# A change to a kernel

A Trainium2 kernel in Tile. Each change is traced through the code before it is run; then its result is given, and at the end why.

## The inputs

From the reference program:

~~~python
D_MODEL = 1024
BATCH = 1
SEQ = 512
DEPTH = 1
HEAD_DIM = 64
NSA_HEADS = D_MODEL // (2 * HEAD_DIM)
NSA_KV_GROUPS = max(1, NSA_HEADS // 4)
NSA_HPG = NSA_HEADS // NSA_KV_GROUPS
NSA_CMP_LEN = 32
NSA_CMP_STRIDE = 16
NSA_CMP_HID = 128
NSA_SEL_BLOCK = 64
NSA_SEL_TOP = 16
NSA_WINDOW = 512
NSA_Q_CHUNK = 64
MOBA_HEADS = D_MODEL // (2 * HEAD_DIM)
MOBA_BLOCK = 256
MOBA_TOP = 3
MOBA_Q_CHUNK = 32
N_EXPERTS = 32
TOP_K = 4
D_FF = 1024
SWIGLU_LIMIT = 7.0
SWIGLU_ALPHA = 1.702
MOE_BLOCK = 128
EPS = 1e-6
NEG = -1e30
FORCE_SCORE = 1e4
NSA_W = NSA_HEADS * HEAD_DIM
NSA_KV_W = NSA_KV_GROUPS * HEAD_DIM
MOBA_W = MOBA_HEADS * HEAD_DIM
MIX_W = NSA_W + MOBA_W
IN_WIDTHS = (NSA_W, NSA_KV_W, NSA_KV_W, NSA_KV_W, NSA_KV_W, NSA_KV_W, NSA_KV_W,
             3 * NSA_HEADS, MOBA_W, MOBA_W, MOBA_W)
IN_W = sum(IN_WIDTHS)
kernel_name = 'hybrid_nsa_moba_moe_block'
_gather_blocks = jax.vmap(jax.vmap(lambda blocks, idx: blocks[idx]))
_drawn_inputs = setup_inputs
def setup_inputs(seed: int = 0) -> dict:
    key = jax.random.key(seed)
    ks = jax.random.split(key, 21)
    n = jax.random.normal
    f32 = jnp.float32
    D = D_MODEL
    return {
        'x': n(ks[0], (BATCH, SEQ, D), f32),
        'c': n(ks[1], (BATCH, D), f32),
        'ada_w': n(ks[2], (DEPTH, D, 6 * D), f32) * (0.5 * D ** -0.5),
        'ada_b': n(ks[3], (DEPTH, 6 * D), f32) * 0.01,
        'ln1_g': 1.0 + 0.01 * n(ks[4], (DEPTH, D), f32),
        'ln2_g': 1.0 + 0.01 * n(ks[5], (DEPTH, D), f32),
        'w_in': n(ks[6], (DEPTH, D, IN_W), f32) * D ** -0.5,
        'nsa_q_gain': 1.0 + 0.01 * n(ks[7], (DEPTH, HEAD_DIM), f32),
        'nsa_k_gain': 1.0 + 0.01 * n(ks[8], (DEPTH, HEAD_DIM), f32),
        'nsa_cmp_pos': 0.1 * n(ks[9], (DEPTH, 2, NSA_CMP_LEN, HEAD_DIM), f32),
        'nsa_cmp_w1': n(ks[10], (DEPTH, 2, NSA_CMP_LEN * HEAD_DIM, NSA_CMP_HID), f32) * (NSA_CMP_LEN * HEAD_DIM) ** -0.5,
        'nsa_cmp_w2': n(ks[11], (DEPTH, 2, NSA_CMP_HID, HEAD_DIM), f32) * NSA_CMP_HID ** -0.5,
        'moba_q_gain': 1.0 + 0.01 * n(ks[12], (DEPTH, HEAD_DIM), f32),
        'moba_k_gain': 1.0 + 0.01 * n(ks[13], (DEPTH, HEAD_DIM), f32),
        'w_out': n(ks[14], (DEPTH, MIX_W, D), f32) * MIX_W ** -0.5,
        'router_w': n(ks[15], (DEPTH, D, N_EXPERTS), f32) * D ** -0.5,
        'router_b': 0.01 * n(ks[16], (DEPTH, N_EXPERTS), f32),
        'exp_w1': n(ks[17], (DEPTH, N_EXPERTS, D, 2 * D_FF), f32) * D ** -0.5,
        'exp_b1': 0.01 * n(ks[18], (DEPTH, N_EXPERTS, 2 * D_FF), f32),
        'exp_w2': n(ks[19], (DEPTH, N_EXPERTS, D_FF, D), f32) * D_FF ** -0.5,
        'exp_b2': 0.01 * n(ks[20], (DEPTH, N_EXPERTS, D), f32),
    }
def setup_inputs(seed=0):
    import zlib
    import numpy as np
    out = dict(_drawn_inputs(seed))
    spreads = {}
    factors = {'ada_b': 3.58,
     'ln1_g': 8.0,
     'ln2_g': 4.694,
     'nsa_q_gain': 8.0,
     'nsa_k_gain': 8.0,
     'nsa_cmp_pos': 4.675,
     'moba_q_gain': 8.0,
     'moba_k_gain': 8.0,
     'router_b': 4.72,
     'exp_b1': 24.57,
     'exp_b2': 64.0}
    for name, (base, spread) in spreads.items():
        noise = np.random.default_rng([zlib.crc32(name.encode()), seed]).standard_normal(out[name].shape)
        drawn = base * np.exp(spread * noise) if base else spread * noise
        out[name] = jnp.asarray(drawn.astype(out[name].dtype))
    for name, factor in factors.items():
        out[name] = (out[name] * factor).astype(out[name].dtype)
    return out
~~~

## The kernel

This version passes the check below. Parts that the changes do not touch are left out, as marked.

~~~python
# ... lines 1 to 3 stand in the diff
from concourse import mybir
from concourse.masks import make_identity
from concourse._compat import with_exitstack
F32 = mybir.dt.float32
F32R = mybir.dt.float32r
BF = mybir.dt.bfloat16
I32 = mybir.dt.int32
AF = mybir.ActivationFunctionType
ALU = mybir.AluOpType
AX = mybir.AxisListType
PSUM = bass.MemoryType.PSUM
P = 128
S = 512
NT = S // P
D = 1024
KD = D // P
DH = 64
NE = 32
FF = 1024
NCMP = 31
# ... lines 24 to 29 stand in the diff
                 exp_b1, exp_w2, exp_b2, out, dbg=None):
    nc = tc.nc
    dbg = dbg or {}
    V, A, G, T = nc.vector, nc.scalar, nc.gpsimd, nc.tensor
    def dump(name, src):
        if name in dbg:
            nc.sync.dma_start(dbg[name], src)
    cst = ctx.enter_context(tc.tile_pool(name="cst", bufs=1))
    rawp = ctx.enter_context(tc.tile_pool(name="rawp", bufs=RAW_BUFS))
    def load_raw(src_aps, name):
        r = rawp.tile([P, 2048], F32, tag="raw", name=name)
# ... lines 41 to 54 stand in the diff
        T.matmul(o, lhi, rhi, start=start, stop=False)
        T.matmul(o, lhi, rlo, start=False, stop=False)
        T.matmul(o, llo, rhi, start=False, stop=stop)
    ident = cst.tile([P, P], F32, name="ident")
    make_identity(nc, ident)
    mhalf = cst.tile([P, 32], F32, name="mhalf")
    G.memset(mhalf, -0.5)
    piota = cst.tile([P, 1], F32, name="piota")
    G.iota(piota, pattern=[[0, 1]], base=0, channel_multiplier=1, allow_small_or_imprecise_dtypes=True)
    siota = cst.tile([P, P], F32, name="siota")
    G.iota(siota, pattern=[[1, P]], base=0, channel_multiplier=0, allow_small_or_imprecise_dtypes=True)
    g2row = cst.tile([P, D], F32, name="g2row")
    def rsqrt(o, ssum, inv_n, tmp):
        p, n = ssum.shape
        V.tensor_scalar(tmp, ssum, inv_n, EPS, op0=ALU.mult, op1=ALU.add)
        G.tensor_tensor(o, tmp, mhalf[:p, :n], op=ALU.pow)
    right = ctx.enter_context(ExitStack())
    rows = right.enter_context(tc.tile_pool(name="rows", bufs=1, side="right"))
    g1row = rows.tile([P, D], F32, name="g1row")
    a2row = rows.tile([P, D], F32, name="a2row")
    sh2row = rows.tile([P, D], F32, name="sh2row")
    left = ctx.enter_context(ExitStack())
    attc = left.enter_context(tc.tile_pool(name="attc", bufs=1))
    gains = attc.tile([P, 4], F32, name="gains")
# ... lines 79 to 81 left out
    dtile = attc.tile([P, 512], F32, name="dtile")
    G.iota(dtile, pattern=[[8, 512]], base=-8 * 384, channel_multiplier=-8, allow_small_or_imprecise_dtypes=True)
    G.affine_select(dtile, dtile, pattern=[[-1, 512]], base=384, channel_multiplier=1,
                    compare_op=ALU.is_ge, fill=NEG)
    dcmp = attc.tile([P, NT, 32], F32, name="dcmp")
    G.iota(dcmp, pattern=[[-1024, NT], [128, 32]], base=124, channel_multiplier=-8,
           allow_small_or_imprecise_dtypes=True)
    G.affine_select(dcmp, dcmp, pattern=[[128, NT], [-16, 32]], base=-31, channel_multiplier=1,
                    compare_op=ALU.is_ge, fill=NEG)
    valid0 = attc.tile([P, 1], F32, name="valid0")
    V.tensor_scalar(valid0, piota, 31.0, None, op0=ALU.is_ge)
    gq = attc.tile([P, 8], F32, name="gq")
# ... lines 94 to 99 left out
    for j in range(4):
        for s in range(2):
            G.memset(slope[:, j, s, :], 0.125 * 2.0 ** -(j + 4 * s + 1))
    zpool = left.enter_context(tc.tile_pool(name="zpool", bufs=1))
    qnT = zpool.tile([P, 4, S], F32, name="qnT")
    qmT = zpool.tile([P, 4, S], F32, name="qmT")
    kmT = zpool.tile([P, 4, S], F32, name="kmT")
# ... lines 107 to 109 left out
    vmob = zpool.tile([P, NT, 512], F32, name="vmob")
    gate3 = zpool.tile([P, NT, 24], F32, name="gate3")
    kcT = zpool.tile([P, 64], F32, name="kcT")
    vcpad = zpool.tile([P, 2, 4, 64], F32, name="vcpad")
    with ExitStack() as zc:
# ... lines 115 to 122 stand in the diff
        V.tensor_scalar(ce, ccol, -80.0, None, op0=ALU.max)
        A.activation(ce, ce, AF.Exp, scale=-1.0)
        V.tensor_scalar(ce, ce, 1.0, None, op0=ALU.add)
        V.reciprocal(ce, ce)
        cond = hp.tile([P, KD], F32, name="cond")
        V.tensor_mul(cond, ccol, ce)
        ln1c = hp.tile([P, KD], F32, name="ln1c")
        nc.scalar.dma_start(ln1c, ln1_g[0].rearrange("(k p) -> p k", p=P))
        selcol = hp.tile([P, 1], F32, name="selcol")
        V.memset(selcol, 0.0)
        for j in range(4):
            V.memset(selcol[32 * j:32 * j + 1], 1.0)
        badd = hp.tile([P, 512], F32, name="badd")
        G.memset(badd, 0.0)
        def ada_chunk(n):
            rr = []
            for kk in range(2):
                def aps(r, kk=kk):
                    return [(r.rearrange("p (k f) -> p k f", k=4),
                             ada_w[0, 512 * kk:512 * kk + 512, 512 * n:512 * n + 512]
                             .rearrange("(k p) f -> p k f", p=P))]
                rr.append(load_raw(aps, f"ada{n}_{kk}"))
            nc.scalar.dma_start(badd[0:1, :], ada_b[0:1, 512 * n:512 * n + 512])
            pm = psm.tile([P, 512], F32, tag="psm", name="pada")
            for kk in range(2):
                for j in range(4):
                    T.matmul(pm[32 * j:32 * j + 32, :],
                             cond[:, 4 * kk + j:4 * kk + j + 1].to_broadcast([P, 32]),
                             rr[kk][:, 512 * j:512 * j + 512], start=(kk == 0), stop=(kk == 1))
            am = hw.tile([P, 512], F32, tag="am", name="am")
            V.tensor_add(am, pm, badd)
            return am
# ... lines 155 to 214 stand in the diff
            return z
        def headnorm(ps, nh):
            sq = hw.tile([P, 512], F32, tag="hsq", name="hsq")
            ssh = hw.tile([P, 8], F32, tag="hss", name="hss")
            tmp = hw.tile([P, 8], F32, tag="htm", name="htm")
            rr = hw.tile([P, 8], F32, tag="hrr", name="hrr")
            A.activation(sq[:, :64 * nh], ps, AF.Square)
            V.tensor_reduce(ssh[:, :nh], sq[:, :64 * nh].rearrange("p (h d) -> p h d", d=64), axis=AX.X, op=ALU.add)
            rsqrt(rr[:, :nh], ssh[:, :nh], 1.0 / DH, tmp[:, :nh])
            return rr
        def to_T(dst, zn, gcol, t, npair):
            pt = psm.tile([P, npair, P], F32, tag="psm", name="pqT")
            for j in range(npair):
                T.transpose(pt[:, j, :], zn[:, P * j:P * j + P], ident)
            V.tensor_mul(dst[:, :, P * t:P * t + P], pt, gcol[:, :, None].to_broadcast([P, npair, P]))
        def post_nq(t, ps):
# ... lines 231 to 247 left out
        def post_kv(t, ps):
# ... lines 249 to 251 left out
            pk = psm.tile([P, 2, 2, 64], F32, tag="psm", name="pk")
            for w in range(2):
                for g in range(2):
                    for par in range(2):
                        T.matmul(pk[64 * par:64 * par + 64, w, g, :],
                                 z[:, 128 * w + 64 * g:128 * w + 64 * g + 64],
                                 ident[:, par::2], start=True, stop=True)
            A.copy(kvT[:, :, :, 64 * t:64 * t + 64], pk)
        def post_kw(t, ps):
            z = evac(ps[:, :280], 280)
            V.tensor_copy(vwin[:, t, :], z[:, 128:256])
            norm_T(knT[:, 1:2, :], z[:, 0:128], ps[:, 0:128], gains[:, 1:2], t, 1)
            ge = hw.tile([P, 24], F32, tag="ge", name="ge")
            V.tensor_scalar(ge, z[:, 256:280], -80.0, None, op0=ALU.max)
            A.activation(ge, ge, AF.Exp, scale=-1.0)
            V.tensor_scalar(ge, ge, 1.0, None, op0=ALU.add)
            V.reciprocal(gate3[:, t, :], ge)
        def post_mob(dst, gcol):
            def f(t, ps):
                z = evac(ps, 512)
                norm_T(dst, z, ps, gcol, t, 4)
# ... lines 273 to 281 stand in the diff
                for par in range(2):
                    nc.scalar.dma_start(pos[64 * par:64 * par + 64, w, :],
                                        nsa_cmp_pos[0, w].rearrange("(m r) d -> r d m", r=2)[par])
            w2 = cp.tile([P, 2, 64], F32, name="cw2")
            nc.scalar.dma_start(w2, nsa_cmp_w2[0].rearrange("w h d -> h w d"))
            kgrow = cp.tile([64, 64], F32, name="kgrow")
            nc.scalar.dma_start(kgrow, nsa_k_gain[0:1, :].to_broadcast([64, 64]))
# ... lines 289 to 292 left out
            for w in range(2):
                w1r = load_raw(lambda r, w=w: [(r.rearrange("p (m f) -> p m f", m=16),
# ... lines 295 to 300 left out
                ph = psm.tile([P, 64], F32, tag="psm", name="ph")
# ... lines 302 to 307 left out
                c0 = 0.7978845608028654
# ... lines 309 to 314 left out
                if w == 0:
                    pkc = psm.tile([64, 64], F32, tag="psm", name="pkc")
# ... lines 317 to 325 left out
                    for g in range(2):
                        V.scalar_tensor_tensor(kcn[32 * g:32 * g + 32, 64 * g:64 * g + 64],
                                               pkc[32 * g:32 * g + 32, :], s3[32 * g:32 * g + 32, :],
                                               kgrow[32 * g:32 * g + 32, :], op0=ALU.mult, op1=ALU.mult)
                    pkT = psm.tile([P, 64], F32, tag="psm", name="pkT")
                    T.transpose(pkT, kcn, ident[:64, :64])
                    A.copy(kcT, pkT)
                else:
                    for g in range(2):
                        hr = cp.tile([P, 4, 32], F32, tag="hr", name="hr", bufs=2)
                        V.tensor_copy(hr, hid[:, None, 32 * g:32 * g + 32].to_broadcast([P, 4, 32]))
                        pv = psm.tile([P, 64], F32, tag="psm", name="pvc")
# ... lines 338 to 364 stand in the diff
        dump("a2row", a2row)
        dump("qnT", qnT)
        dump("kmT", kmT)
        dump("knT", knT)
        dump("kcT", kcT)
        dump("vcpad", vcpad)
        dump("gate3", gate3)
    oTp = right.enter_context(tc.tile_pool(name="oTp", bufs=1, side="right"))
# ... lines 373 to 375 left out
    with ExitStack() as ac:
        ap = ac.enter_context(tc.tile_pool(name="ap", bufs=2))
        ap1 = ac.enter_context(tc.tile_pool(name="ap1", bufs=1))
        pss = ac.enter_context(tc.tile_pool(name="pss", bufs=3, space=PSUM))
        pst = ac.enter_context(tc.tile_pool(name="pst", bufs=3, space=PSUM))
        pso = ac.enter_context(tc.tile_pool(name="pso", bufs=2, space=PSUM))
        def head(qT, kT, s, slope_h, gsrc):
            sm = ap.tile([P, 4, 4], F32, tag="sm", name="sm", bufs=4)
            tiles = []
            for i in range(NT):
                n = P * (i + 1)
                ps = pss.tile([P, 512], F32, tag="pss", name="ps")
# ... lines 388 to 407 stand in the diff
                blk = seq[b0:b0 + 4]
                pt = pst.tile([P, 512], F32, tag="pst", name="pp")
                for q, (j, i) in enumerate(blk):
                    T.transpose(pt[:, P * q:P * q + P], tiles[i][:, P * j:P * j + P], ident)
                w = P * len(blk)
                if b0 == 4:
                    V.tensor_copy(PT[:, P * b0:P * b0 + w], pt[:, :w])
                else:
                    A.copy(PT[:, P * b0:P * b0 + w], pt[:, :w])
            return PT
        def pv(po, s, PT, vt, first, last):
            for j in range(NT):
                T.matmul(po[64 * s:64 * s + 64, P * j:512], vt(j), PT[:, OFF[j]:OFF[j] + 512 - P * j],
# ... lines 421 to 425 left out
        for i in range(NT):
            ps = pss.tile([P, 4, 2, 32], F32, tag="pss", name="psc")
# ... lines 428 to 437 left out
            sm = ap.tile([P, 4, 2], F32, tag="scs", name="scs")
# ... lines 439 to 443 left out
            pc = ap.tile([P, 2, 4, 32], F32, tag="pc", name="pc")
            for s in range(2):
                V.tensor_mul(pc[:, s], sc[:, :, s, :], sm[:, :, s][:, :, None].to_broadcast([P, 4, 32]))
            pt = pst.tile([P, 512], F32, tag="pst", name="ppc")
# ... lines 448 to 461 left out
        for m in range(4):
            po = pso.tile([P, S], F32, tag="pso", name="po")
            for s in range(2):
                h = 2 * m + s
                PT = head(qmT[:, m, :], kmT[:, m, :], s, 2.0 ** -(h + 1), None)
                pv(po, s, PT, lambda t: vmob[:, t, 64 * h:64 * h + 64], True, True)
            finish(po, 4 + m)
        dump("ohi", ohi.bitcast(F32))
# ... lines 470 to 476 stand in the diff
    pos_e = mp.tile([P, NT, NE], F32, name="pos_e")
    aux = mp.tile([P, NT, NE, 4], F32R, name="aux")
    gatef = mp.tile([P, NT, NE], F32, name="gatef")
    biasr = mp.tile([64, 3072], F32R, name="biasr")
    bsel = mp.tile([64, NE], F32R, name="bsel")
    V.tensor_add(bsel, ident[:64, 0:32], ident[:64, 32:64])
    out_rows = out.rearrange("b s d -> (b s) d")
# ... lines 484 to 489 stand in the diff
        rbrow = op1.tile([P, NE], F32, name="rbrow")
        nc.scalar.dma_start(rbrow, router_b[0:1, :].to_broadcast([P, NE]))
        stack4 = op1.tile([P, NE], F32, name="stack4")
        V.tensor_reduce(stack4, ident.rearrange("p (j e) -> p e j", j=4), axis=AX.X, op=ALU.add)
        onesf = op1.tile([P, NE], F32, name="onesf")
        V.memset(onesf, 1.0)
        toki = op1.tile([P, NT], F32, name="toki")
        for t in range(NT):
            V.tensor_scalar(toki[:, t:t + 1], piota, float(P * t), None, op0=ALU.add)
        def b_aps(src):
            return lambda r: [(r[32 * s:32 * s + 32, :src.shape[1]], src) for s in range(2)]
# ... lines 501 to 508 stand in the diff
                A.copy(biasr[32:64, o + q:o + q + 1024], lo[32:64].bitcast(F32))
        ps = [[psw.tile([P, 512], F32, tag="psw", name=f"pw{t}_{h}") for h in range(2)] for t in range(NT)]
        for cc in range(4):
            def aps(r):
                rv = r.rearrange("p (k f) -> p k f", k=2)
                if cc < 2:
                    return [(rv[64 * s:64 * s + 64],
# ... lines 516 to 522 stand in the diff
                    for h in range(2):
                        mm3(ps[t][h], ohi[:, k, P * t:P * t + P], olo[:, k, P * t:P * t + P],
                            parts[j][0][:, 512 * h:512 * h + 512], parts[j][1][:, 512 * h:512 * h + 512],
                            k == 0, k == 7)
        for t in range(NT):
            xt = op.tile([P, D], F32, tag="xt2", name="xt2")
            nc.scalar.dma_start(xt, x[0, P * t:P * t + P, :])
            xm = op.tile([P, D], F32, tag="xm", name="xm")
            for h in range(2):
                hs = slice(512 * h, 512 * h + 512)
                V.tensor_mul(xm[:, hs], ps[t][h], g1row[:, hs])
            V.tensor_add(xm, xm, xt)
            nc.scalar.dma_start(out_rows[P * t:P * t + P, :], xm)
            st = op.tile([P, 4], F32, tag="st2", name="st2")
# ... lines 537 to 544 left out
            for h in range(2):
                pt = psw.tile([P, 4, P], F32, tag="psw", name="ph2")
# ... lines 547 to 563 left out
            sm = op.tile([P, 4], F32, tag="rts", name="rts")
# ... lines 565 to 586 left out
        V.tensor_scalar(trib, siota, piota, None, op0=ALU.is_gt)
# ... lines 588 to 594 left out
        cnt = mp.tile([P, NE], F32, name="cnt")
        V.tensor_copy(cnt, pp[:, NT, :])
        pre = op1.tile([P, NT, NE], F32, name="pre")
        V.tensor_copy(pre, pp[:, :NT, :])
        dif = op1.tile([P, NT, NE], F32, name="dif")
        for t in range(NT):
            V.scalar_tensor_tensor(pos_e[:, t, :], cnt, toki[:, t:t + 1], pre[:, t, :], op0=ALU.add, op1=ALU.subtract)
        V.tensor_sub(dif, pre, pos_e)
        V.tensor_mul(dif, dif, mask)
        V.tensor_add(pos_e, pos_e, dif)
        dump("pos", pos_e)
    right.close()
    if "nomoe" in dbg:
        return
# ... lines 609 to 614 stand in the diff
    def act_half(pu, pool):
        gm = pool.tile([P, 512], F32, tag="gm", name="gm")
        lc = pool.tile([P, 512], F32, tag="lc", name="lc")
        sg = pool.tile([P, 512], F32, tag="sg", name="sg")
# ... lines 619 to 632 stand in the diff
        G.indirect_dma_start(out=out_rows, out_offset=bass.IndirectOffsetOnAxis(ap=icol, axis=0),
# ... lines 634 to 712 stand in the diff
    slot = ov.tile([P, 3, NE], F32, name="slot")
    shift = ov.tile([P, 3, NE], F32, name="shift")
    eid = ov.tile([P, 3, NE], F32, name="eid")
    for b in range(3):
        V.tensor_scalar(over[:, b, :], cnt, float(P * (b + 1)), None, op0=ALU.is_gt)
        G.memset(shift[:, b, :], float(P * (b + 1)))
        V.tensor_copy(eid[:, b, :], siota[:, 0:NE])
    of = over.rearrange("p b e -> p (b e)")
    V.tensor_tensor_scan(slot.rearrange("p b e -> p (b e)"), of, of, 0.0, op0=ALU.add, op1=ALU.bypass)
    nblk = ov.tile([P, 1], I32, name="nblk")
    V.tensor_copy(nblk, slot[:, 2, NE - 1:NE])
    it = ov.tile([P, 1], F32, name="it")
    V.memset(it, 1.0)
    nv = nc.values_load(nblk[0:1, 0:1], min_val=0, max_val=15)
    with tc.For_i(0, nv, 1):
        m = ov.tile([P, 3, NE], F32, name="m")
        junk = ov.tile([P, 3, NE], F32, name="junk")
        V.scalar_tensor_tensor(m, slot, it, over, op0=ALU.is_equal, op1=ALU.mult)
        V.tensor_scalar(it, it, 1.0, None, op0=ALU.add)
        sums = ov.tile([P, 2], F32, name="sums")
        V.scalar_tensor_tensor(junk, m, 1.0, shift, op0=ALU.mult, op1=ALU.mult, accum_out=sums[:, 0:1])
        V.scalar_tensor_tensor(junk, m, 1.0, eid, op0=ALU.mult, op1=ALU.mult, accum_out=sums[:, 1:2])
# ... lines 735 to 742 left out
        V.tensor_reduce(ptok, tmp, axis=AX.X, op=ALU.add)
# ... lines 744 to 746 left out
        oh = ov.tile([P, NT, P], F32R, name="oho")
# ... lines 748 to 752 left out
        pi = psx.tile([P, 2], F32, tag="psx", name="pio")
        for t in range(NT):
            T.matmul(pi, ohf[:, t, :], inf[:, t, :], start=(t == 0), stop=(t == NT - 1))
        info = ov.tile([P, 2], F32, name="infoo")
        V.tensor_copy(info, pi)
        idx = ov.tile([P, 1], I32, name="idxo")
# ... lines 759 to 764 left out
        sel = bcr.to_broadcast([64, P])
        XT = ov.tile([P, KD, P], F32, name="XTo")
        for k in range(KD):
            pt = psx.tile([P, P], F32, tag="psx", name="pxto")
# ... lines 769 to 774 left out
        ew1 = exp_w1[0, bass.ds(er, 1)].rearrange("o d f -> (o d) f")
        ew2 = exp_w2[0, bass.ds(er, 1)].rearrange("o d f -> (o d) f")
        py = psy.tile([P, 2, 512], F32, tag="psy", name="pyo")
        for n in range(2):
            T.matmul(py[:, n, :], sel, biasr[:, 2048 + 512 * n:2560 + 512 * n], start=True, stop=False)
        for h in range(2):
            pu = psu.tile([P, 2, 512], F32, tag="psu", name="puo")
            for g in range(2):
                c0 = 1024 * g + 512 * h
                T.matmul(pu[:, g, :], sel, biasr[:, c0:c0 + 512], start=True, stop=False)
                for kk in range(2):
                    r = load_raw(lambda r: [(r.rearrange("p (k f) -> p k f", k=4),
                                             ew1[512 * kk:512 * kk + 512, c0:c0 + 512]
                                             .rearrange("(k p) f -> p k f", p=P))], "w1o")
# ... lines 789 to 795 stand in the diff
                r0 = 512 * h + 256 * kk
                r = load_raw(lambda r: [(r.rearrange("p (k f) -> p k f", k=2),
                                         ew2[r0:r0 + 256, :].rearrange("(k p) f -> p k f", p=P))], "w2o")
                for j in range(2):
                    for n in range(2):
                        c1 = 1024 * j + 512 * n
                        T.matmul(py[:, n, :], aT[:, 2 * kk + j, :], r[:, c1:c1 + 512], start=False,
                                 stop=(h == 1 and kk == 1 and j == 1))
        emit(py, info[:, 1:2], idx, ov)
_INS = ["x", "c", "ada_w", "ada_b", "ln1_g", "ln2_g", "w_in", "nsa_q_gain", "nsa_k_gain", "nsa_cmp_pos",
        "nsa_cmp_w1", "nsa_cmp_w2", "moba_q_gain", "moba_k_gain", "w_out", "router_w", "router_b", "exp_w1",
        "exp_b1", "exp_w2", "exp_b2"]
_OUTS = [((1, 512, 1024), "float32")]
def kernel(**inputs):
    import numpy as _np
    import concourse.bacc as _bacc
    import concourse.tile as _tile
    from concourse import mybir as _mybir
    from concourse.bass_utils import run_bass_kernel_spmd as _run
    nc = _bacc.Bacc("TRN2", target_bir_lowering=False, num_devices=1)
    arrays, args = {}, []
    for name in _INS:
        a = _np.ascontiguousarray(inputs[name])
        arrays[f"in_{name}_dram"] = a
        args.append(nc.dram_tensor(f"in_{name}_dram", a.shape, _mybir.dt.from_np(a.dtype), kind="ExternalInput").ap())
# ... lines 821 to 827 stand in the diff
~~~

## The check

Each version is built for the chip and then run in the instruction-level simulator with its race detector on. The run must end, and the outputs must be finite and agree with the reference within bounds. A version can fail by a data race, a semaphore race, a deadlock, NaN or inf, wrong values, a read of memory that it has not written, or a refusal by the build. The simulator fills memory that was never written with NaN and refuses most reads of bytes that still belong to an earlier tile. Tile gives a tile its slot at its first write; tiles of one tag take their slots in the order in which the code first writes them, while other ready work may be reordered; a deadlock over slots is found when the kernel is built.

## Change 1, to the kernel above

~~~diff
--- before.py
+++ after.py
@@ -1,3 +1,4 @@
+import itertools
 from contextlib import ExitStack
 import concourse.bass as bass
 import concourse.tile as tile
@@ -24,6 +25,9 @@
 EPS = 1e-6
 NEG = -1e30
 RAW_BUFS = 7
+LO_CYCLE = 8
+LOOKAHEAD = 1
+WS_BUFS = 4
 @with_exitstack
 def block_kernel(ctx, tc, x, c, ada_w, ada_b, ln1_g, ln2_g, w_in, nsa_q_gain, nsa_k_gain, nsa_cmp_pos,
                  nsa_cmp_w1, nsa_cmp_w2, moba_q_gain, moba_k_gain, w_out, router_w, router_b, exp_w1,
@@ -41,14 +45,19 @@
         for dst, src in src_aps(r):
             nc.sync.dma_start(dst, src)
         return r
-    def split(pool, r, n=2048, h=1024):
+    def split(pool, r, n=2048, h=1024, eng=itertools.repeat(nc.vector)):
         parts = []
         for o in range(0, n, h):
             w = min(h, n - o)
             hi = pool.tile([P, 1024], F32R, tag="whi", name="whi")
             lo = pool.tile([P, 1024], F32R, tag="wlo", name="wlo")
             A.copy(hi[:, :w], r[:, o:o + w])
-            V.tensor_sub(lo[:, :w], r[:, o:o + w], hi[:, :w].bitcast(F32))
+            lo_eng = next(eng)
+            if lo_eng is V:
+                V.tensor_sub(lo[:, :w], r[:, o:o + w], hi[:, :w].bitcast(F32))
+            else:
+                G.scalar_tensor_tensor(lo[:, :w], hi[:, :w].bitcast(F32), -1.0, r[:, o:o + w],
+                                       op0=ALU.mult, op1=ALU.add)
             parts.append((hi, lo))
         return parts
     def mm3(o, lhi, llo, rhi, rlo, start, stop):
@@ -115,8 +124,8 @@
         hp = zc.enter_context(tc.tile_pool(name="hp", bufs=1))
         hw = zc.enter_context(tc.tile_pool(name="hw", bufs=2))
         wsz = zc.enter_context(tc.tile_pool(name="wsz", bufs=3))
-        psz = zc.enter_context(tc.tile_pool(name="psz", bufs=4, space=PSUM))
-        psm = zc.enter_context(tc.tile_pool(name="psm", bufs=4, space=PSUM))
+        psz = zc.enter_context(tc.tile_pool(name="psz", bufs=5, space=PSUM))
+        psm = zc.enter_context(tc.tile_pool(name="psm", bufs=3, space=PSUM))
         ccol = hp.tile([P, KD], F32, name="ccol")
         nc.scalar.dma_start(ccol, c[0].rearrange("(k p) -> p k", p=P))
         ce = hp.tile([P, KD], F32, name="ce")
@@ -155,60 +164,58 @@
         xT = (qmT, kmT)
         hhi = hp.tile([P, KD, S], F32R, name="hhi")
         hlo = hp.tile([P, KD, S], F32R, name="hlo")
-        with tc.tile_pool(name="early", bufs=2) as ep:
-            ss = ep.tile([P, NT], F32, name="ss", bufs=1)
-            st = ep.tile([P, NT], F32, name="st", bufs=1)
-            rs = ep.tile([P, NT], F32, name="rs", bufs=1)
-            for t in range(NT):
-                xt = ep.tile([P, D], F32, tag="xt", name="xt")
-                nc.scalar.dma_start(xt, x[0, P * t:P * t + P, :])
-                A.activation(hlo[:, 2 * t:2 * t + 2, :].rearrange("p a b -> p (a b)"), xt, AF.Square, accum_out=ss[:, t:t + 1])
-                rsqrt(rs[:, t:t + 1], ss[:, t:t + 1], 1.0 / D, st[:, t:t + 1])
-                V.tensor_scalar(xt, xt, rs[:, t:t + 1], None, op0=ALU.mult)
-                for h in range(2):
-                    pt = psz.tile([P, 4, P], F32, tag="psz", name="pxT")
-                    for k in range(4):
-                        T.transpose(pt[:, k, :], xt[:, 128 * (4 * h + k):128 * (4 * h + k) + 128], ident)
-                    A.copy(xT[h][:, :, P * t:P * t + P], pt)
-            sc1sh1 = psm.tile([P, 16], F32, tag="psm", name="sc1sh1")
-            for n in range(4):
-                am = ada_chunk(n)
+        early = ExitStack()
+        ep = early.enter_context(tc.tile_pool(name="early", bufs=2))
+        ss = ep.tile([P, NT], F32, name="ss", bufs=1)
+        st = ep.tile([P, NT], F32, name="st", bufs=1)
+        rs = ep.tile([P, NT], F32, name="rs", bufs=1)
+        for t in range(NT):
+            xt = ep.tile([P, D], F32, tag="xt", name="xt")
+            nc.sync.dma_start(xt, x[0, P * t:P * t + P, :])
+            A.activation(hlo[:, 2 * t:2 * t + 2, :].rearrange("p a b -> p (a b)"), xt, AF.Square,
+                         accum_out=ss[:, t:t + 1])
+            rsqrt(rs[:, t:t + 1], ss[:, t:t + 1], 1.0 / D, st[:, t:t + 1])
+            V.tensor_scalar(xt, xt, rs[:, t:t + 1], None, op0=ALU.mult)
+            for h in range(2):
+                pt = psz.tile([P, 4, P], F32, tag="psz", name="pxT")
+                for k in range(4):
+                    T.transpose(pt[:, k, :], xt[:, 128 * (4 * h + k):128 * (4 * h + k) + 128], ident)
+                A.copy(xT[h][:, :, P * t:P * t + P], pt)
+        modc = hp.tile([P, 2, 2, 4], F32, name="modc")
+        a1c = hp.tile([P, KD], F32, name="a1c")
+        def h_half(h):
+            pc = psm.tile([P, 2, 4], F32, tag="psm", name="pc")
+            for j in range(2):
+                am = ada_chunk(2 * j + h)
                 for q in range(4):
-                    T.matmul(sc1sh1[:, 4 * n + q:4 * n + q + 1], am[:, 128 * q:128 * q + 128], selcol,
-                             start=True, stop=True)
-            modc = hp.tile([P, 16], F32, name="modc")
-            A.copy(modc, sc1sh1)
-            a1c = hp.tile([P, KD], F32, name="a1c")
-            V.scalar_tensor_tensor(a1c, modc[:, 8:16], 1.0, ln1c, op0=ALU.add, op1=ALU.mult)
-            for k in range(KD):
-                xk = xT[k // 4][:, k % 4, :]
-                V.tensor_scalar(xk, xk, a1c[:, k:k + 1], modc[:, k:k + 1], op0=ALU.mult, op1=ALU.add)
+                    T.matmul(pc[:, j, q:q + 1], am[:, 128 * q:128 * q + 128], selcol, start=True, stop=True)
+            V.tensor_copy(modc[:, h], pc)
+            V.scalar_tensor_tensor(a1c[:, 4 * h:4 * h + 4], modc[:, h, 1, :], 1.0, ln1c[:, 4 * h:4 * h + 4],
+                                   op0=ALU.add, op1=ALU.mult)
+            for j in range(4):
+                k = 4 * h + j
+                xk = xT[h][:, j, :]
+                A.activation(xk, xk, AF.Identity, scale=a1c[:, k:k + 1], bias=modc[:, h, 0, j:j + 1])
                 V.tensor_copy(hhi[:, k, :], xk)
                 V.tensor_sub(hlo[:, k, :], xk, hhi[:, k, :].bitcast(F32))
-            dump("hTa", qmT)
-            dump("hTb", kmT)
-        def zgroup(c0, n, post):
+        def zgroup(c0, n, post, mid=None):
             ps = [psz.tile([P, 512], F32, tag="psz", name=f"pz{t}") for t in range(NT)]
             for kk in range(2):
                 def aps(r, kk=kk):
                     return [(r[:, :4 * n].rearrange("p (k f) -> p k f", k=4),
                              w_in[0, 512 * kk:512 * kk + 512, c0:c0 + n].rearrange("(k p) f -> p k f", p=P))]
                 parts = split(wsz, load_raw(aps, f"win{c0}_{kk}"), 4 * n, 2 * n)
-                def mm(j, t):
-                    k = 4 * kk + j
-                    hi, lo = parts[j // 2]
-                    cs = slice(n * (j % 2), n * (j % 2) + n)
-                    mm3(ps[t][:, :n], hhi[:, k, P * t:P * t + P], hlo[:, k, P * t:P * t + P],
-                        hi[:, cs], lo[:, cs], k == 0, k == KD - 1)
-                if kk == 0:
+                for t in range(NT):
                     for j in range(4):
-                        for t in range(NT):
-                            mm(j, t)
-                else:
-                    for t in range(NT):
-                        for j in range(4):
-                            mm(j, t)
+                        k = 4 * kk + j
+                        hi, lo = parts[j // 2]
+                        cs = slice(n * (j % 2), n * (j % 2) + n)
+                        mm3(ps[t][:, :n], hhi[:, k, P * t:P * t + P], hlo[:, k, P * t:P * t + P],
+                            hi[:, cs], lo[:, cs], k == 0, k == KD - 1)
+                    if kk == 1:
                         post(t, ps[t])
+                if kk == 0 and mid is not None:
+                    mid()
         def evac(src, n):
             z = hw.tile([P, 512], F32, tag="zcp", name="zcp")
             A.copy(z[:, :n], src)
@@ -273,9 +280,28 @@
             return f
         def post_vm(t, ps):
             A.copy(vmob[:, t, :], ps)
-        zgroup(0, 512, post_nq)
-        zgroup(512, 512, post_kv)
-        zgroup(1024, 280, post_kw)
+        ones4 = hp.tile([P, P], F32, name="ones4")
+        V.tensor_copy(ones4, selcol.to_broadcast([P, P]))
+        nc.scalar.dma_start(a2row, ln2_g[0:1, :].to_broadcast([P, D]))
+        def mod_row(n):
+            am = ada_chunk(n)
+            pr = psm.tile([P, 512], F32, tag="psm", name="prow")
+            T.matmul(pr, ones4, am, start=True, stop=True)
+            hs = slice(512 * (n % 2), 512 * (n % 2) + 512)
+            if n < 6:
+                A.copy(g1row[:, hs], pr)
+            elif n < 8:
+                A.copy(sh2row[:, hs], pr)
+            elif n < 10:
+                V.scalar_tensor_tensor(a2row[:, hs], pr, 1.0, a2row[:, hs], op0=ALU.add, op1=ALU.mult)
+            else:
+                A.copy(g2row[:, hs], pr)
+        h_half(0)
+        zgroup(0, 512, post_nq, lambda: h_half(1))
+        early.close()
+        zgroup(512, 512, post_kv, lambda: mod_row(4))
+        mod_row(5)
+        zgroup(1024, 280, post_kw, lambda: mod_row(6))
         with tc.tile_pool(name="cmpp", bufs=1) as cp:
             pos = cp.tile([P, 2, 16], F32, name="pos")
             for w in range(2):
@@ -338,27 +364,11 @@
                         T.matmul(pv, hr.rearrange("p a n -> p (a n)"), w2[:, 1, :], start=True, stop=True)
                         for j in range(4):
                             V.tensor_scalar(vcpad[:, g, j, :], pv, bmask[:, j:j + 1], None, op0=ALU.mult)
-        zgroup(1304, 512, post_mob(qmT, gq[:, 4:8]))
-        zgroup(1816, 512, post_mob(kmT, gains[:, 3:4].to_broadcast([P, 4])))
-        zgroup(2328, 512, post_vm)
-        ones4 = hp.tile([P, P], F32, name="ones4")
-        V.tensor_copy(ones4, selcol.to_broadcast([P, P]))
-        with tc.tile_pool(name="late", bufs=1) as lp:
-            ln2row = lp.tile([P, D], F32, name="ln2row")
-            nc.scalar.dma_start(ln2row, ln2_g[0:1, :].to_broadcast([P, D]))
-            for n in range(4, 12):
-                am = ada_chunk(n)
-                pr = psm.tile([P, 512], F32, tag="psm", name="prow")
-                T.matmul(pr, ones4, am, start=True, stop=True)
-                hs = slice(512 * (n % 2), 512 * (n % 2) + 512)
-                if n < 6:
-                    A.copy(g1row[:, hs], pr)
-                elif n < 8:
-                    A.copy(sh2row[:, hs], pr)
-                elif n < 10:
-                    V.scalar_tensor_tensor(a2row[:, hs], pr, 1.0, ln2row[:, hs], op0=ALU.add, op1=ALU.mult)
-                else:
-                    A.copy(g2row[:, hs], pr)
+        zgroup(1304, 512, post_mob(qmT, gq[:, 4:8]), lambda: mod_row(7))
+        mod_row(8)
+        zgroup(1816, 512, post_mob(kmT, gains[:, 3:4].to_broadcast([P, 4])), lambda: mod_row(9))
+        mod_row(10)
+        zgroup(2328, 512, post_vm, lambda: mod_row(11))
         dump("g1row", g1row)
         dump("sh2row", sh2row)
         dump("g2row", g2row)
@@ -388,20 +398,18 @@
                 T.matmul(ps[:, :n], qT[64 * s:64 * s + 64, P * i:P * i + P], kT[64 * s:64 * s + 64, :n],
                          start=True, stop=True)
                 sb = ap.tile([P, 512], F32, tag="sb", name="sb", bufs=3)
-                V.tensor_tensor_reduce(sb[:, :n], ps[:, :n], dtile[:, 384 - P * i:512 - P * i + P * i],
-                                       scale=1.0, scalar=4 * NEG,
-                                       op0=ALU.add, op1=ALU.max, accum_out=sm[:, 0, i:i + 1])
-                V.tensor_scalar(sm[:, 1, i:i + 1], sm[:, 0, i:i + 1], -0.125 * slope_h, None, op0=ALU.mult)
+                V.tensor_tensor_reduce(sb[:, :n], ps[:, :n], dtile[:, 384 - P * i:512],
+                                       scale=-0.125 * slope_h, scalar=-NEG,
+                                       op0=ALU.add, op1=ALU.min, accum_out=sm[:, 0, i:i + 1])
                 pr = ap.tile([P, 512], F32, tag="pr", name="pr", bufs=6)
-                A.activation(pr[:, :n], sb[:, :n], AF.Exp, scale=0.125 * slope_h, bias=sm[:, 1, i:i + 1],
-                             accum_out=sm[:, 2, i:i + 1])
-                V.reciprocal(sm[:, 3, i:i + 1], sm[:, 2, i:i + 1])
-                if gsrc is None:
-                    V.tensor_scalar(pr[:, :n], pr[:, :n], sm[:, 3, i:i + 1], None, op0=ALU.mult)
-                else:
-                    V.tensor_scalar(pr[:, :n], pr[:, :n], sm[:, 3, i:i + 1], gate3[:, i, gsrc:gsrc + 1],
-                                    op0=ALU.mult, op1=ALU.mult)
+                A.activation(pr[:, :n], sb[:, :n], AF.Exp, scale=-1.0, bias=sm[:, 0, i:i + 1],
+                             accum_out=sm[:, 1, i:i + 1])
                 tiles.append(pr)
+            V.reciprocal(sm[:, 2, :], sm[:, 1, :])
+            for i in range(NT):
+                pr, n = tiles[i], P * (i + 1)
+                G.tensor_scalar(pr[:, :n], pr[:, :n], sm[:, 2, i:i + 1],
+                                1.0 if gsrc is None else gate3[:, i, gsrc:gsrc + 1], op0=ALU.mult, op1=ALU.mult)
             PT = ap.tile([P, 1280], F32, tag="PT", name="PT", bufs=3)
             seq = [(j, i) for j in range(NT) for i in range(j, NT)]
             for b0 in range(0, 10, 4):
@@ -470,7 +478,6 @@
         dump("olo", olo.bitcast(F32))
     left.close()
     mp = ctx.enter_context(tc.tile_pool(name="mp", bufs=1))
-    wsm = ctx.enter_context(tc.tile_pool(name="wsm", bufs=3))
     h2hi = mp.tile([P, NT, D], F32R, name="h2hi")
     h2lo = mp.tile([P, NT, D], F32R, name="h2lo")
     mask = mp.tile([P, NT, NE], BF, name="mask")
@@ -484,6 +491,7 @@
     with ExitStack() as oc:
         op = oc.enter_context(tc.tile_pool(name="op", bufs=2))
         op1 = oc.enter_context(tc.tile_pool(name="op1", bufs=1))
+        wst = oc.enter_context(tc.tile_pool(name="wst", bufs=3))
         psw = oc.enter_context(tc.tile_pool(name="psw", bufs=8, space=PSUM))
         rw = op1.tile([P, KD, NE], F32, name="rw")
         nc.scalar.dma_start(rw, router_w[0].rearrange("(k p) e -> p k e", p=P))
@@ -501,8 +509,8 @@
         for o, src in ((0, exp_b1[0]), (2048, exp_b2[0])):
             br = load_raw(b_aps(src), "braw")
             for q in range(0, src.shape[1], 1024):
-                hi = wsm.tile([P, 1024], F32R, tag="whi", name="bhi")
-                lo = wsm.tile([P, 1024], F32R, tag="wlo", name="blo")
+                hi = wst.tile([P, 1024], F32R, tag="whi", name="bhi")
+                lo = wst.tile([P, 1024], F32R, tag="wlo", name="blo")
                 A.copy(hi[:64], br[:64, q:q + 1024])
                 V.tensor_sub(lo[:64], br[:64, q:q + 1024], hi[:64].bitcast(F32))
                 A.copy(biasr[0:32, o + q:o + q + 1024], hi[0:32].bitcast(F32))
@@ -516,7 +524,7 @@
                              w_out[0, 256 * s + 128 * cc:256 * s + 128 * cc + 128, :]
                              .rearrange("(k d) f -> d k f", d=64)) for s in range(2)]
                 return [(rv, w_out[0, 256 * cc:256 * cc + 256, :].rearrange("(k p) f -> p k f", p=P))]
-            parts = split(wsm, load_raw(aps, f"wo{cc}"))
+            parts = split(wst, load_raw(aps, f"wo{cc}"))
             for j in range(2):
                 k = 2 * cc + j
                 for t in range(NT):
@@ -609,6 +617,7 @@
     ex = ctx.enter_context(ExitStack())
     xp = ex.enter_context(tc.tile_pool(name="xp", bufs=2))
     ep = ex.enter_context(tc.tile_pool(name="ep", bufs=2))
+    wsm = ex.enter_context(tc.tile_pool(name="wsm", bufs=WS_BUFS))
     psu = ctx.enter_context(tc.tile_pool(name="psu", bufs=2, space=PSUM))
     psy = ctx.enter_context(tc.tile_pool(name="psy", bufs=1, space=PSUM))
     psx = ctx.enter_context(tc.tile_pool(name="psx", bufs=2, space=PSUM))
@@ -619,14 +628,16 @@
         V.tensor_scalar(gm, pu[:, 0, :], 7.0, None, op0=ALU.min)
         A.activation(sg, gm, AF.Sigmoid, scale=1.702)
         V.tensor_scalar(lc, pu[:, 1, :], 7.0, -7.0, op0=ALU.min, op1=ALU.max)
-        V.scalar_tensor_tensor(lc, lc, 1.0, gm, op0=ALU.add, op1=ALU.mult)
-        G.tensor_mul(lc, lc, sg)
+        G.scalar_tensor_tensor(lc, lc, 1.0, gm, op0=ALU.add, op1=ALU.mult)
+        G.scalar_tensor_tensor(lc, lc, 1.0, sg, op0=ALU.mult, op1=ALU.mult)
+        return lc
+    def act_T(lc):
         pt = psx.tile([P, 4, P], F32, tag="psx", name="pat")
         for j in range(4):
             T.transpose(pt[:, j, :], lc[:, P * j:P * j + P], ident)
         return pt
     def emit(py, gcol, icol, pool):
-        ys = pool.tile([P, D], F32, tag="ys", name="ys")
+        ys = pool.tile([P, D], F32, tag="ys", name="ys", bufs=1)
         for n in range(2):
             V.scalar_tensor_tensor(ys[:, 512 * n:512 * n + 512], py[:, n, :], gcol,
                                    g2row[:, 512 * n:512 * n + 512], op0=ALU.mult, op1=ALU.mult)
@@ -634,79 +645,105 @@
                              in_=ys, in_offset=None, compute_op=ALU.add, bounds_check=S - 1, oob_is_err=True)
     def prep(pair):
         e0 = 2 * pair
-        oh = xp.tile([P, NT, 2, P], F32R, tag="oh", name="oh")
-        for t in range(NT):
-            V.tensor_tensor(oh[:, t], siota[:, None, :].to_broadcast([P, 2, P]),
-                            pos_e[:, t, e0:e0 + 2][:, :, None].to_broadcast([P, 2, P]), op=ALU.is_equal)
+        oh = xp.tile([P, NT, 2, P], F32R, tag="oh", name="oh", bufs=1)
         info = xp.tile([P, 2, 4], F32, tag="info", name="info")
         idx = xp.tile([P, 2], I32, tag="idx", name="idx")
-        pi = psx.tile([P, 2, 4], F32, tag="psx", name="pi")
-        for q in range(2):
+        XT = xp.tile([P, KD, 2, 2 * P], F32R, tag="XT", name="XT")
+        def slots():
             for t in range(NT):
-                T.matmul(pi[:, q, :], oh[:, t, q, :], aux[:, t, e0 + q, :], start=(t == 0), stop=(t == NT - 1))
-        V.tensor_copy(info, pi)
-        V.tensor_copy(idx, info[:, :, 0])
-        V.tensor_add(info[:, :, 3], info[:, :, 1], info[:, :, 2])
-        XT = xp.tile([P, KD, 2, 2 * P], F32R, tag="XT", name="XT")
-        for k in range(KD):
+                V.tensor_tensor(oh[:, t], siota[:, None, :].to_broadcast([P, 2, P]),
+                                pos_e[:, t, e0:e0 + 2][:, :, None].to_broadcast([P, 2, P]), op=ALU.is_equal)
+        def infos():
+            pi = psx.tile([P, 2, 4], F32, tag="psx", name="pi")
+            for q in range(2):
+                for t in range(NT):
+                    T.matmul(pi[:, q, :], oh[:, t, q, :], aux[:, t, e0 + q, :], start=(t == 0), stop=(t == NT - 1))
+            V.tensor_copy(info, pi)
+            V.tensor_copy(idx, info[:, :, 0])
+            V.tensor_add(info[:, :, 3], info[:, :, 1], info[:, :, 2])
+        def gather(k):
             pt = psx.tile([P, 2, 2 * P], F32, tag="psx", name="pxt")
             for v, h in enumerate((h2hi, h2lo)):
                 for t in range(NT):
                     T.matmul(pt[:, v, :], h[:, t, P * k:P * k + P], oh[:, t].rearrange("p q s -> p (q s)"),
                              start=(t == 0), stop=(t == NT - 1))
             A.copy(XT[:, k], pt)
-        return XT, info, idx
-    def expert(e, XT, info, idx, mid=None):
+        return [slots] + [lambda k=k: gather(k) for k in range(KD)] + [infos], (XT, info, idx)
+    def w_src(i):
+        e, c = divmod(i, 12)
+        if c < 8:
+            h, g, kk = c // 4, (c // 2) % 2, c % 2
+            c0 = 1024 * g + 512 * h
+            return lambda r: [(r.rearrange("p (k f) -> p k f", k=4),
+                               exp_w1[0, e, 512 * kk:512 * kk + 512, c0:c0 + 512].rearrange("(k p) f -> p k f", p=P))]
+        r0 = 256 * (c - 8)
+        return lambda r: [(r.rearrange("p (k f) -> p k f", k=2),
+                           exp_w2[0, e, r0:r0 + 256, :].rearrange("(k p) f -> p k f", p=P))]
+    lo_engines = itertools.cycle([V] * (LO_CYCLE - 1) + [G])
+    chunks = {}
+    def ready(i):
+        if i < 12 * NE and i not in chunks:
+            chunks[i] = split(wsm, load_raw(w_src(i), f"w{i}"), eng=lo_engines)
+    steps, cur = prep(0)
+    for f in steps:
+        f()
+    steps = []
+    late = []
+    for e in range(NE):
         q = e % 2
+        XT, info, idx = cur
         sel = bsel[:, e:e + 1].to_broadcast([64, P])
-        us = []
-        for h in range(2):
-            pu = psu.tile([P, 2, 512], F32, tag="psu", name="pu")
-            for g in range(2):
-                c0 = 1024 * g + 512 * h
-                T.matmul(pu[:, g, :], sel, biasr[:, c0:c0 + 512], start=True, stop=False)
-                for kk in range(2):
-                    def aps(r):
-                        return [(r.rearrange("p (k f) -> p k f", k=4),
-                                 exp_w1[0, e, 512 * kk:512 * kk + 512, c0:c0 + 512].rearrange("(k p) f -> p k f", p=P))]
-                    parts = split(wsm, load_raw(aps, f"w1_{e}_{h}_{g}_{kk}"))
-                    for j in range(4):
-                        k = 4 * kk + j
-                        hi, lo = parts[j // 2]
-                        cs = slice(512 * (j % 2), 512 * (j % 2) + 512)
-                        mm3(pu[:, g, :], XT[:, k, 0, P * q:P * q + P], XT[:, k, 1, P * q:P * q + P],
-                            hi[:, cs], lo[:, cs], False, k == KD - 1)
-            us.append(pu)
-            if h == 0 and mid is not None:
-                mid()
-        py = psy.tile([P, 2, 512], F32, tag="psy", name="py")
-        for n in range(2):
-            T.matmul(py[:, n, :], sel, biasr[:, 2048 + 512 * n:2560 + 512 * n], start=True, stop=False)
-        for h in range(2):
-            pt = act_half(us[h], ep)
-            ahi = ep.tile([P, 4, P], F32R, tag="ahi", name="ahi")
-            alo = ep.tile([P, 4, P], F32R, tag="alo", name="alo")
-            A.copy(ahi, pt)
-            V.tensor_sub(alo, pt, ahi.bitcast(F32))
-            for kk in range(2):
-                def aps(r):
-                    r0 = 512 * h + 256 * kk
-                    return [(r.rearrange("p (k f) -> p k f", k=2),
-                             exp_w2[0, e, r0:r0 + 256, :].rearrange("(k p) f -> p k f", p=P))]
-                parts = split(wsm, load_raw(aps, f"w2_{e}_{h}_{kk}"))
+        us, acts = [], []
+        if q == 1 and e + 1 < NE:
+            steps, nxt = prep((e + 1) // 2)
+        for c in range(12):
+            i = 12 * e + c
+            for a in range(LOOKAHEAD + 1):
+                ready(i + a)
+            parts = chunks.pop(i)
+            if c < 8:
+                h, g, kk = c // 4, (c // 2) % 2, c % 2
+                if c % 4 == 0:
+                    pu = psu.tile([P, 2, 512], F32, tag="psu", name="pu")
+                    us.append(pu)
+                if kk == 0:
+                    c0 = 1024 * g + 512 * h
+                    T.matmul(pu[:, g, :], sel, biasr[:, c0:c0 + 512], start=True, stop=False)
+                for j in range(4):
+                    k = 4 * kk + j
+                    hi, lo = parts[j // 2]
+                    cs = slice(512 * (j % 2), 512 * (j % 2) + 512)
+                    mm3(pu[:, g, :], XT[:, k, 0, P * q:P * q + P], XT[:, k, 1, P * q:P * q + P],
+                        hi[:, cs], lo[:, cs], False, k == KD - 1)
+            else:
+                if c == 8:
+                    py = psy.tile([P, 2, 512], F32, tag="psy", name="py")
+                    for n in range(2):
+                        T.matmul(py[:, n, :], sel, biasr[:, 2048 + 512 * n:2560 + 512 * n], start=True, stop=False)
                 for j in range(2):
+                    k = 2 * (c - 8) + j
+                    ahi, alo = acts[k // 4]
                     for n in range(2):
-                        mm3(py[:, n, :], ahi[:, 2 * kk + j, :], alo[:, 2 * kk + j, :],
+                        mm3(py[:, n, :], ahi[:, k % 4, :], alo[:, k % 4, :],
                             parts[j][0][:, 512 * n:512 * n + 512], parts[j][1][:, 512 * n:512 * n + 512],
-                            False, h == 1 and kk == 1 and j == 1)
-        emit(py, info[:, q, 3:4], idx[:, q:q + 1], ep)
-    nxt = [prep(0)]
-    for e in range(NE):
-        cur = nxt[-1]
-        if e % 2 == 1 and e + 1 < NE:
-            expert(e, *cur, mid=lambda: nxt.append(prep((e + 1) // 2)))
-        else:
-            expert(e, *cur)
+                            False, k == KD - 1)
+            if late and c == 0:
+                late.pop()()
+            if c in (3, 7):
+                lc = act_half(us[c // 4], ep)
+            if c in (5, 8):
+                pt = act_T(lc)
+                ahi = ep.tile([P, 4, P], F32R, tag="ahi", name="ahi")
+                alo = ep.tile([P, 4, P], F32R, tag="alo", name="alo")
+                A.copy(ahi, pt)
+                V.tensor_sub(alo, pt, ahi.bitcast(F32))
+                acts.append((ahi, alo))
+            if steps:
+                steps.pop(0)()
+        late.append(lambda py=py, info=info, idx=idx, q=q: emit(py, info[:, q, 3:4], idx[:, q:q + 1], ep))
+        if q == 1 and e + 1 < NE:
+            cur = nxt
+    late.pop()()
     ex.close()
     ov = ctx.enter_context(tc.tile_pool(name="ov", bufs=1))
     over = ov.tile([P, 3, NE], F32, name="over")
@@ -789,7 +826,7 @@
                     for j in range(4):
                         T.matmul(pu[:, g, :], XT[:, 4 * kk + j, :], r[:, 512 * j:512 * j + 512], start=False,
                                  stop=(kk == 1 and j == 3))
-            pt = act_half(pu, ov)
+            pt = act_T(act_half(pu, ov))
             aT = ov.tile([P, 4, P], F32, name="aTo")
             A.copy(aT, pt)
             for kk in range(2):
@@ -821,7 +858,7 @@
     for i, (shape, dtype) in enumerate(_OUTS):
         dt = _mybir.dt.from_np(_np.dtype(dtype))
         args.append(nc.dram_tensor(f"out_{i}_dram", shape, dt, kind="ExternalOutput").ap())
-    with _tile.TileContext(nc) as tc:
+    with _tile.TileContext(nc, schedule_with_timeline_sim=True) as tc:
         block_kernel(tc, *args)
     r = _run(nc, [arrays], core_ids=[0])
     return r.results[0]["out_0_dram"]
~~~

### Trace

1. Diff in order.
 - Imports `itertools`; adds `LO_CYCLE = 8`, `LOOKAHEAD = 1`, `WS_BUFS = 4`.
 - `split` picks V or G for `lo` (tags whi, wlo).
 - PSUM pools become psz 5, psm 3.
 - `early` becomes an explicit stack. `h_half(h)` replaces the four-chunk prologue (psm tile pc; hp tiles modc, a1c; hhi, hlo, qmT, kmT).
 - `zgroup` gains `mid` and one loop order.
 - `mod_row(n)` is spread among the zgroups; ln2_g lands in a2row and the late pool goes.
 - `head` folds a negative scale into the reduction, and normalisation moves to G.
 - wsm splits into wst (3, in oc) and wsm (4, in ex).
 - `act_half` and `act_T` separate; ys gets bufs=1.
 - `prep` returns steps, oh gets bufs=1, and the expert loop is flattened into 12 chunks with a late emit.
 - `schedule_with_timeline_sim=True` is added.

2. `split`. The V branch is unchanged. The G branch computes `hi * -1.0 + r`, which is r - hi, the same value. All operands are SBUF, so the Trainium skill's PSUM page, which bars GpSimd from PSUM, is not violated. If `lo_eng is V` were false for the default iterator, the G branch would still give the right number. Width `:w` agrees on all three operands.

3. PSUM in the first phase is 5 + 3 = 8 one-bank slots. Can psm run dry at 3? In `h_half`, pada for j=0 is written and read into am, then pc is first written, then pada for j=1, so two are live. `mod_row` holds pada until am is made, then prow. The visible cmp tiles ph, pkc, pkT and pvc follow one another. `norm_T`'s body is left out. A zgroup holds 4 psz slots and frees them at its posts. No printed line holds four psm tiles.

4. Do the `h_half` indices match the old layout? Before, columns 0:8 (n=0,1) were bias and 8:16 (n=2,3) scale. Now j=0 takes chunk h and j=1 takes chunk 2+h. Thus `modc[:, h, 0, j]` is shift for k=4h+j, and `modc[:, h, 1, :]` feeds a1c[4h:4h+4] with ln1c of the same columns. The Identity activation gives a1c*x + shift with [P,1] pointers. The pc matmuls are single-matmul groups in one bank. Each start clears bits rather than data, so earlier columns survive until the copy.

5. Who writes hhi before zgroup 0 reads it? kk=0 reads k=0..3, made by `h_half(0)`. `mid` runs `h_half(1)` after those matmuls are coded, and kk=1 reads k=4..7. At t=0, kk=0 the start falls on k=0; stop falls on k=7, after which post runs. hlo doubles as Square scratch: t=3 writes hlo[:,6:8], and later `tensor_sub` overwrites each k; Tile tracks these accesses. kmT is used by `h_half(1)` before the 1816 group refills it, and qmT's use ends before the 1304 group.

6. `early.close()` after zgroup 0: ep's last visible reads are the transposes, the rsqrt inputs and the scaling of xt by `rs`. No SBUF pool opened above it stays open, so the stack order holds; cmpp opens later. hp tiles made while ep is open (modc, a1c) were also made under the old early pool. Peak space does not gain a simultaneous pool, since the 8 KiB early pool and cmpp still never coexist.

7. `mod_row` coverage: 4, 5, 6, 7, 8, 9, 10, 11, each once. ones4 is written before the first. The a2row DMA precedes n=8, which multiplies half 0 in place; n=9 does half 1. `ada_chunk` reuses badd; its DMA write after the previous read is ordered by Tile.

8. `head`. The dtile slice `384 - P * i:512` equals the old one, since -P*i+P*i cancels. For i=3, 0:512 is 512 wide, equal to n. With f = 0.125*slope, sb = -f*(ps+d), and min over sb is -f*max. Exp(-sb + min) is exp(f*(v-max)), as before. Masked entries become about +1e30*f, above the true minimum, and exp of the negative huge value is 0. The initial 1e30 exceeds all valid values. Is the accumulator taken after scale? The old call had scale 1.0 and cannot tell; the Trainium skill does not say. The instruction's argument order suggests scaling before reduction, which leaves some risk.

9. Row 1 of sm gets four sums, then one reciprocal fills row 2. G multiplies pr by `sm[:, 2, i:i+1]` and either 1.0 or gate3, all SBUF fp32. Four pr tiles are live against bufs=6, and the transposes read only columns up to P*(i+1), which were written.

10. wst takes 24 KiB while oc is open, as wsm did. In the expert phase, per partition: raw 57344, cst about 5280, mp about 48640, xp 4096 + 32768 + about 128, ep 12288 + 4096 + 8192, wsm 32768. The total is 205600 bytes, against about 212992 usable. The margin is about 7.2 KiB, with unseen mp tiles the only unknown. PSUM: psu 4, psy 2, psx 2, which is 8 banks.

11. Chunk slots. At i=0, chunks 0 and 1 take 4 whi and 4 wlo. At i=1, chunk 2 needs chunk 0's two, whose matmuls are coded earlier. At i=383, `i < 12 * NE` stops the lookahead. Every split waits only on matmuls coded before it, so no cycle forms.

12. Expert body. c=0,4 make pu; kk=0 starts each g bank with the bias and k=7 stops it. pu 0 is read at c=3 and pu 1 at c=7, so both slots free for expert e+1. acts[0] is appended at c=5 and read at c=8,9 (k=0..3). acts[1] is appended at c=8, after c=8's matmuls on acts[0], and read at c=10,11 (k=4..7). w2 rows 256(c-8)+128j match k. act_T at c=5 reads lc from c=3; its two psx slots alternate with gathers that evacuate at once.

13. Late emit: py of e is read in e+1 at c=0, while the next py is first written at c=8, so one psy slot suffices. Does prep finish in time? Ten steps occupy c=0..9 of an odd expert. For e=1, XT of pair 1 takes slot 2; for e=3, pair 2 takes pair 0's slot, last read in e=1. info of pair 0 is last read by the emit at e=2, c=0, before e=3 rewrites it. oh with one slot is rewritten after the prior `infos`. The lambdas bind py, info, idx and q by default arguments, so they do not drift; the last `late.pop()()` precedes `ex.close()`.

14. `act_half` on G: (lc+1)*gm, then times sg, SBUF operands, elementwise in place, each core on its own partitions. The overflow loop wraps it in `act_T`, so pt is still the PSUM tile. Loop variable `c` shadows the argument, whose last read is ccol's DMA.

15. Weighing: no fault was met. The riskiest new access is the late read of the single py slot and info, closed by `if late and c == 0: late.pop()()` ahead of `if c == 8`. What remains is accumulator scaling, G's operation support and the new scheduler flag. The forecast is that the version passes.

Verdict before the run: it passes the check (chance of passing: 85 in 100).

### Result

The version was refused by the build.

~~~text
ValueError: I-3932: Engine Pool is invalid for TensorScalarPtr instruction. Must be DVE. A scalar_tensor_tensor runs only on the Vector engine (DVE), and the compiler refuses the program. Use nc.vector.scalar_tensor_tensor
  line 862, in kernel: block_kernel(tc, *args)
  line 702, in block_kernel: ready(i + a)
  line 686, in ready: chunks[i] = split(wsm, load_raw(w_src(i), f"w{i}"), eng=lo_engines)
  line 59, in split: G.scalar_tensor_tensor(lo[:, :w], hi[:, :w].bitcast(F32), -1.0, r[:, o:o + w],
~~~

## Trying a fix

The build refuses a `scalar_tensor_tensor` on Pool. Message line 59 is the G branch of `split`, reached through `ready` at lines 686 and 702. The earlier callers of `split` use the default iterator and stay on V. `lo_engines` gives seven V and then one G; each chunk draws two, so the eighth draw, the second half of chunk 3, is the first on G. That is `ready(i + a)` with i = 2 and a = 1. The change added this branch, and step 2 checked only its value and memory. A repair that keeps this half on Pool has to give r - hi in an instruction Pool takes: `G.tensor_tensor`, which `rsqrt` already uses, with `ALU.subtract`. `act_half` has the same slip twice: its product goes back to `G.tensor_mul`, and its add-and-multiply, one instruction only on Vector, goes back to V.

~~~diff
--- before.py
+++ after.py
@@ -57,6 +57,5 @@
                 V.tensor_sub(lo[:, :w], r[:, o:o + w], hi[:, :w].bitcast(F32))
             else:
-                G.scalar_tensor_tensor(lo[:, :w], hi[:, :w].bitcast(F32), -1.0, r[:, o:o + w],
-                                       op0=ALU.mult, op1=ALU.add)
+                G.tensor_tensor(lo[:, :w], r[:, o:o + w], hi[:, :w].bitcast(F32), op=ALU.subtract)
             parts.append((hi, lo))
         return parts
@@ -629,6 +628,6 @@
         A.activation(sg, gm, AF.Sigmoid, scale=1.702)
         V.tensor_scalar(lc, pu[:, 1, :], 7.0, -7.0, op0=ALU.min, op1=ALU.max)
-        G.scalar_tensor_tensor(lc, lc, 1.0, gm, op0=ALU.add, op1=ALU.mult)
-        G.scalar_tensor_tensor(lc, lc, 1.0, sg, op0=ALU.mult, op1=ALU.mult)
+        V.scalar_tensor_tensor(lc, lc, 1.0, gm, op0=ALU.add, op1=ALU.mult)
+        G.tensor_mul(lc, lc, sg)
         return lc
     def act_T(lc):
~~~

All three Pool uses of the refused instruction are gone, and one lo half in eight still goes to Pool. The replacements add no tile and no space, and keep the values. The build stopped at chunk 3, so the rest of the expert loop, the space total of step 10 and every number are still unproved. The scaled `min` reduction in `head` is the largest remaining risk. Passing is still the likelier end. Chance of passing: 77 in 100.

The patched version passed the check.

The run confirms the cure: `split` now subtracts with a plain two-input `G.tensor_tensor`, and the whole program builds and passes the check (the patched version was not run on a chip). It adds no ordering. It gives up one part of the change, the move of the fused add-and-multiply in `act_half` from V to G. No run tested either hunk alone, so the refusal of the two `act_half` calls rests on the stated rule.

## Why change 1 failed

The message supplies the rule that decides the case: `scalar_tensor_tensor` runs only on the Vector engine, whatever its operands, values or memory. Before the change, `split` subtracted with `V.tensor_sub`, and `act_half` kept its fused step on V and gave G only a plain product, so no printed line asked Pool for this form.

On a chip. The build refuses this version, so no program exists and nothing reaches a chip.

The trace in hindsight. Step 2 went wrong. It checked the value and the memory of the G branch, then closed without asking whether Pool accepts the instruction. Its remark that the G branch "would still give the right number" for the default iterator is false for the same reason: the build would refuse that call too. Step 14 repeated this for the two calls in `act_half`, and step 11 ran the chunk slots without running `next(eng)`.

The printed lines held a hint: every printed `scalar_tensor_tensor` of the kernel before the change is on V. That is a hint, not a rule.

Step 15's "no fault was met" was therefore wrong, and it named "G's operation support" as remaining, yet forecast a pass instead of settling it. Step 6 has a slip that did not decide the result: its list of `hp` tiles made while `ep` is open leaves out `kvT` and `ones4`, which the change makes before `early.close()` and the old code made after the early pool had closed. Step 8's doubt about scaling before the reduction did not come true in the check: those lines stand unchanged in the patched version, which passed. The byte total in step 10 recounts correctly to 205600.

To carry over. When a change moves work from Vector to Pool, check each exact instruction against the engines that the build accepts, besides its operands and arithmetic: here `scalar_tensor_tensor` was refused on Pool, while `tensor_tensor` with `ALU.subtract` and `tensor_mul` passed there.
